# A change to a kernel

A Trainium2 kernel in raw Bass. Each change is traced through the code before it is run; then its result is given, and at the end why.

## The inputs

From the reference program:

~~~python
D_MODEL = 2048
BATCH = 1
SEQ = 256
DEPTH = 1
GRID_W = 64
CTX_LEN = 256
EPS = 1e-6
MLA_HEADS = 8
MLA_NOPE = 128
MLA_ROPE = 64
MLA_V = 128
MLA_Q_RANK = 512
MLA_KV_RANK = 512
MLA_SCALE = (MLA_NOPE + MLA_ROPE) ** -0.5
ROPE_BASE = 10000.0
NA_HEADS = 4
NA_HEAD_DIM = 128
NA_KH = 8
NA_KW = 16
NA_SCALE = NA_HEAD_DIM ** -0.5
FN_GROUPS = 4
FN_CH = 128
MLA_WIDTH = MLA_HEADS * MLA_V
NA_WIDTH = NA_HEADS * NA_HEAD_DIM
FN_WIDTH = FN_GROUPS * FN_CH
MIX_WIDTH = MLA_WIDTH + NA_WIDTH + FN_WIDTH
IN_SPLITS = (MLA_Q_RANK, MLA_KV_RANK, MLA_ROPE, NA_WIDTH, NA_WIDTH, NA_WIDTH, FN_WIDTH)
IN_COLS = sum(IN_SPLITS)
D_FF = 5632
CONV_W = 3
Q_BLOCK = 128
HEAD_DIM = 64
A_Q_HEADS = 16
A_KV_HEADS = 4
A_GROUP = A_Q_HEADS // A_KV_HEADS
WINDOW = 128
B_HEADS = 16
BLOCK = 128
D_FF_2 = ((8 * D_MODEL // 3 + 255) // 256) * 256
A_Q_W = A_Q_HEADS * HEAD_DIM
A_KV_W = A_KV_HEADS * HEAD_DIM
B_W = B_HEADS * HEAD_DIM
IN_WIDTH = sum(IN_SPLITS_2)
_drawn_inputs = setup_inputs
def setup_inputs(seed=0):
    out = dict(first_inputs(seed))
    for name, value in second_inputs(seed + 1).items():
        if name != "x":
            out[name + "_2"] = value
    return out
def setup_inputs(seed=0):
    import zlib
    import numpy as np
    out = dict(_drawn_inputs(seed))
    spreads = {}
    factors = {'g_attn': 7.577,
     'g_ffn': 3.292,
     'g_q': 8.0,
     'g_kv': 8.0,
     'na_rpb': 8.0,
     'conv_b': 4.058,
     'norm_mix_g_2': 5.144,
     'sink_logits_2': 17.777,
     'norm_ffn_g_2': 4.065,
     'norm_final_g_2': 7.653}
    for name, (base, spread) in spreads.items():
        noise = np.random.default_rng([zlib.crc32(name.encode()), seed]).standard_normal(out[name].shape)
        drawn = base * np.exp(spread * noise) if base else spread * noise
        out[name] = __import__('jax').numpy.asarray(drawn.astype(out[name].dtype))
    for name, factor in factors.items():
        out[name] = (out[name] * factor).astype(out[name].dtype)
    return out
~~~

## The kernel

This version passes the check below. Parts that the changes do not touch are left out, as marked.

~~~python
from contextlib import ExitStack
import numpy as np
import concourse.bass as bass
from concourse import mybir
F32 = mybir.dt.float32
F32R = mybir.dt.float32r
ALU = mybir.AluOpType
ACT = mybir.ActivationFunctionType
AX_X = mybir.AxisListType.X
P = 128
D = 2048
T = 256
KT = D // P
FF = 5632
FT = FF // P
R = 4
LEAD = R
CH = 1024
GW = 512
CPG = KT // 2
EPS = 1e-6
BIG = 1e30
MLA_H, NOPE, ROPE, VD, RANK = 8, 128, 64, 128, 512
RT = RANK // P
MLA_SCALE = (NOPE + ROPE) ** -0.5
NA_H, NA_ROWS, GRID_W, NA_KH, NA_KW = 4, 4, 64, 8, 16
# ... lines 27 to 36 left out
for _name, _n in (("c", KT), ("c_ctx", KT), ("b_mod", 6 * KT), ("g_attn", KT), ("g_ffn", KT),
                  ("g_q", RT), ("g_kv", RT), ("conv_w", 3 * 2 * FT), ("conv_b", 2 * FT),
                  ("g_final", KT), ("g_mix2", KT), ("g_ffn2", KT), ("g_final2", KT),
                  ("sink", 2 * A_H), ("eps", 1)):
# ... lines 41 to 47 left out
BASE = {}
N_CHUNKS = 0
for _s, _g, _n in STAGES:
    BASE[_s] = N_CHUNKS
# ... lines 52 to 54 left out
for _s, _k in (("ckv", 2), ("qn", 1), ("kn", 2), ("vn", 2), ("f", 1), ("ukv", 2)):
    for _i in range(CPG):
        EXTRA[BASE[_s] + _i] = _k
ATT_EXTRA = 16
for _i in range(R, 28):
# ... lines 60 to 63 left out
    for _ in range(EXTRA.get(_c, 0) + (ATT_EXTRA if _c == BASE["out"] + R - 1 else 0)):
# ... lines 65 to 69 left out
SUMS = {}
N_SUMS = 0
for _s, _n in (("cq", 4), ("ckv", 8), ("kr", 2), ("qn", 4), ("kn", 8), ("uq", 12), ("ukv", 16),
               ("out", 16), ("up", 88), ("down", 16), ("qa", 8), ("kva", 2), ("qkb", 16),
               ("gates", 32), ("bra", 16), ("brb", 16), ("out2", 16), ("up2", 88), ("down2", 16)):
    SUMS[_s] = N_SUMS
# ... lines 76 to 78 left out
for _s, _n in (("vn", 4), ("f", 2), ("ukv", 16), ("kva", 2), ("vb", 4)):
    ROWS[_s] = N_ROWS
    N_ROWS += _n
NORM = {}
# ... lines 83 to 90 stand in the diff
    f = np.float32
    n = ROPE // 4
    freqs = (f(10000.0) ** (-np.arange(n, dtype=f) / f(n))).astype(f)
    pos = np.arange(T)
# ... lines 95 to 129 left out
def two_blocks(nc, xT, ctxT, vecs_d, w_mod, w_in, w_uq, w_ukv, rpb, w_fnet, w_out, w_up, w_down,
               w_in2, w_bra, w_brb, w_out2, w_up2, w_down2,
               base_tab, rope_tab, dft_tab, na_mask, stick_tab, dist_tab, outT):
    ctx = ExitStack()
    with ctx:
        def sem(name):
            return ctx.enter_context(nc.semaphore(name))
        top = [-(-nc.sbuf_base // 32) * 32]
        def place(name, shape, dt=F32, at=None):
            size = 4 * int(np.prod(shape[1:]))
            if at is None:
                at = top[0]
                top[0] += -(-size // 32) * 32
            assert at + size <= nc.sbuf_usable_end, (name, at + size - nc.sbuf_usable_end)
            return nc.alloc_sbuf_tensor_at(name, shape, dt, offset=at), at
        raw, _ = place("raw", [P, R, CH])
        hi, _ = place("hi", [P, R, CH], F32R)
        lo, _ = place("lo", [P, R, CH], F32R)
        x, _ = place("x", [P, KT, T])
        pair, _ = place("pair", [P, KT, 2, T], F32R)
        tmp, tmp_at = place("tmp", [P, 4, T])
        base, _ = place("base", [P, 2 * P + 2])
        ident, ones, pick = base[:, 0:P], base[:, P:2 * P], base[0:4, 2 * P:2 * P + 2]
        vecs, _ = place("vecs", [P, NV])
        mod, _ = place("mod", [P, 2, 6 * KT])
        csil, _ = place("csil", [P, KT, 2])
        csplit, _ = place("csplit", [P, KT, 4], F32R)
        gain, _ = place("gain", [P, 3, KT])
        std, _ = place("std", [P, T])
        rinv, _ = place("rinv", [P, 2, T])
        small, _ = place("small", [P, 8 * 24])
        rope, rope_at = place("rope", [P, 2 * T + P])
        cos, sin, rot = rope[:, 0:T], rope[:, T:2 * T], rope[:, 2 * T:2 * T + P]
        reg = top[0]
        K1 = 1024
        ctxpair, _ = place("ctxpair", [P, KT, 2, T], F32R, reg)
        cq, _ = place("cq", [P, RT, T], at=reg + 32 * K1)
        mrows, _ = place("mrows", [P, 2, GW], at=reg + 32 * K1)
        ckv, _ = place("ckv", [P, RT, 2, T], at=reg + 36 * K1)
        cqn, _ = place("cqn", [P, RT, 2, T], F32R, reg + 44 * K1)
        ckvn, _ = place("ckvn", [P, 2, RT, 2, T], F32R, reg + 52 * K1)
        kre, _ = place("kre", [P, 2, T], at=reg + 68 * K1)
        kro, _ = place("kro", [P, 2, T], at=reg + 70 * K1)
        qn, _ = place("qn", [P, NA_H, T], at=reg + 72 * K1)
        kn, _ = place("kn", [P, NA_H, 2, T], at=reg + 76 * K1)
        vn, _ = place("vn", [P, 4, GW], at=reg + 84 * K1)
        f_sb, _ = place("f_sb", [P, 2, GW], at=reg + 92 * K1)
        ctx_x, _ = place("ctx_x", [P, KT, T], at=reg + 76 * K1)
        dft, _ = place("dft", [P, 4 * T + 2 * P], at=reg)
        wfn, _ = place("wfn", [P, FN_G, P], at=reg + 5 * K1)
        uv, _ = place("uv", [P, FN_G, 2 * T], at=reg + 7 * K1)
        spec, _ = place("spec", [P, FN_G, T], at=reg + 15 * K1)
        knope, _ = place("knope", [P, MLA_H, 2, T], at=reg)
        v_sb, _ = place("v_sb", [P, 4, MLA_H * VD], at=reg + 16 * K1)
        qnope, _ = place("qnope", [P, MLA_H, T], at=reg + 32 * K1)
        qrope, _ = place("qrope", [P, MLA_H // 2, T], at=reg + 40 * K1)
        prob, _ = place("prob", [P, 2, 2, 2 * T], at=reg + 44 * K1)
        probT, _ = place("probT", [P, 2, 4, T], at=reg + 52 * K1)
# ... lines 188 to 193 stand in the diff
        ka, _ = place("ka", [P, 2, T], at=reg + 8 * K1)
        va, _ = place("va", [P, 2, A_KV * HD], at=reg + 10 * K1)
        qkb, _ = place("qkb", [P, 2 * PAIRS, T], at=reg + 12 * K1)
        vb, _ = place("vb", [P, 2, B_H * HD], at=reg + 28 * K1)
        gates, _ = place("gates", [P, 2 * KT, T], at=reg + 36 * K1)
        W3 = 3 * P
        sa, _ = place("sa", [P, 2, 2, W3], at=reg + 68 * K1)
        saT, _ = place("saT", [P, 2, 2, W3], at=reg + 74 * K1)
        sp_, _ = place("sp_", [P, 2, 2, W3], at=reg + 80 * K1)
        zb, _ = place("zb", [P, 3, 2, W3], at=reg + 86 * K1)
        lnb, _ = place("lnb", [P, 2, W3], at=tmp_at)
        dist, _ = place("dist", [P, 2 * P], at=tmp_at + 3 * K1)
        stick, _ = place("stick", [P, 4 * P], at=rope_at)
        pair2, _ = place("pair2", [P, KT, 2, T], F32R, reg)
        ps = ctx.enter_context(nc.psum_tensor("ps", [P, 8, 512], F32))
        def vec(name, i=0, n=1, it=None, per=0):
            o = VEC[name][0] + i
            if it is None:
                return vecs[:, o:o + n]
            return vecs[:, bass.ds(it * per + o, n)]
# ... lines 214 to 216 left out
        mod_rows, mod_turned, hi_ready, lo_ready, weights_used = sem("mod_rows"), sem("mod_turned"), sem("hi_ready"), sem("lo_ready"), sem("weights_used")
        sums_ready, rows_copied = sem("sums_ready"), sem("rows_copied")
        csplit_hi, csplit_lo = sem("csplit_hi"), sem("csplit_lo")
        extra_used, mod_sum, late_mod, x_again = sem("extra_used"), sem("mod_sum"), sem("late_mod"), sem("x_again")
        silu_c, mod_ready, gain_ready = sem("silu_c"), sem("mod_ready"), sem("gain_ready")
        sq_ready, sq_used, std_ready, rinv_ready = sem("sq_ready"), sem("sq_used"), sem("std_ready"), sem("rinv_ready")
        scaled, norm_hi, norm_lo = sem("scaled"), sem("norm_hi"), sem("norm_lo")
# ... lines 224 to 229 left out
        exps, recips, probs = sem("exps"), sem("recips"), sem("probs")
        flipped, flips_copied, mixed = sem("flipped"), sem("flips_copied"), sem("mixed")
        bias_masked = sem("bias_masked")
        resid = sem("resid")
        centre, sides, silu_done, prod = sem("centre"), sem("sides"), sem("silu_done"), sem("prod")
        hid_hi, hid_lo = sem("hid_hi"), sem("hid_lo")
        tmp_read, qb_scaled, gated, merged = (sem("tmp_read"), sem("qb_scaled"),
                                                         sem("gated"), sem("merged"))
        m_hi, m_lo = sem("m_hi"), sem("m_lo")
        sw_scores, sw_biased, sw_max, sw_neg = sem("sw_scores"), sem("sw_biased"), sem("sw_max"), sem("sw_neg")
        sw_exps, sw_sum, sw_probs, sw_flip, sw_flipc = (sem("sw_exps"), sem("sw_sum"), sem("sw_probs"),
                                                       sem("sw_flip"), sem("sw_flipc"))
# ... lines 242 to 247 stand in the diff
        def slot(c):
            return position(c) % R
        def load(e, p, dst, src, it=None, per=0):
            prev = p - R
            if prev >= len(SEQ):
                e.wait_ge(lo_ready, plus(prev - N_EXTRA + 1, it, per))
            elif prev >= 0:
                kind, i = SEQ[prev]
                if kind == "weights":
                    e.wait_ge(lo_ready, plus(i + 1, it, per))
# ... lines 258 to 264 left out
        def pieces(c, *parts):
            r = raw[:, slot(c), :]
            ds = [p[:, c % R, :] for p in parts]
            if BASE["kr"] <= c < BASE["kr"] + 2:
                src = r[:, 0:CH // 2].rearrange("p (k n) -> p k n", n=ROPE)
                ds = [d.rearrange("p (k j n) -> p k j n", j=2, n=ROPE) for d in ds]
                return [[d[:, :, j] for d in ds] + [src] for j in range(2)]
            if BASE["uq"] <= c < BASE["ukv"]:
                n = 2 * 2 * (NOPE + ROPE)
                src = r[:, 0:n].rearrange("p (k m n) -> p k m n", k=2, m=2)
# ... lines 275 to 282 left out
        def split_hi(e, a, b, it=None, per=0):
            for c in range(a, min(b, N_CHUNKS)):
                e.wait_ge(landed[slot(c)], plus(16 * (position(c) // R + 1), it, 16 * per // R))
                if c >= R:
                    e.wait_ge(weights_used, plus(c - R + 1, it, per))
                for h, r in pieces(c, hi):
                    m = e.activation(h, r, ACT.Copy)
                m.then_inc(hi_ready, 1)
        def split_lo(e, a, b, it=None, per=0):
            for c in range(a, min(b, N_CHUNKS)):
                e.wait_ge(hi_ready, plus(c + 1, it, per))
                for l, h, r in pieces(c, lo, hi):
                    m = e.tensor_tensor(l, r, h.bitcast(F32), ALU.subtract)
                m.then_inc(lo_ready, 1)
                if EXTRA.get(c, 0):
                    i = SEQ[position(c) + 1][1]
                    accumulate(e, i, i + EXTRA[c])
# ... lines 300 to 332 left out
        def group(e, c0, n_chunks, kpc, w, jobs, it=None, per=0, need=None):
# ... lines 334 to 426 left out
        def _(e):
# ... lines 428 to 436 left out
            for r in range(NA_ROWS):
                a0 = NA_KH - 1 - r
                src = rpb[:, :, a0:a0 + NA_ROWS, :].rearrange("w h a c -> w h (a c)")
# ... lines 440 to 444 left out
        def squares(e, name, src, bank_free=None):
            t0, s0, idx, n = NORM[name]
            if name not in ("x", "ctx"):
                e.wait_ge(norm_lo, sum(NORM[q][3] for q in PAIRED if NORM[q][2] < idx))
            for s in range(n // 2):
                if s0 + s >= 2:
                    e.wait_ge(sq_used, s0 + s - 1)
                e.activation(tmp[:, 2 * ((s0 + s) % 2):2 * ((s0 + s) % 2) + 2, :], src(2 * s), ACT.Square)\
                    .then_inc(sq_ready, 1)
            e.wait_ge(sq_used, s0 + n // 2)
            if idx >= 1:
                e.wait_ge(rinv_ready, idx)
            e.activation(std[:], ps[:, STAT[name], 0:T], ACT.Sqrt, bias=vec("eps"), scale=1.0 / (n * P))\
                .then_inc(std_ready, 1)
        STAT = {"x": 2, "ctx": 3, "cq": 0, "ckv": 5, "ckvc": 6, "ffn": 0, "fin": 0, "mix2": 1, "ffn2": 0, "fin2": 0}
        def stats(e, name):
            t0, s0, idx, n = NORM[name]
            for s in range(n // 2):
                e.wait_ge(sq_ready, s0 + s + 1)
                for k in range(2):
# ... lines 465 to 470 stand in the diff
            e.reciprocal(rinv[:, slot, :], std[:]).then_inc(rinv_ready, 1)
            e.wait_ge(rinv_ready, idx + 1)
        def norm_scale(e, name, t, src, g, slot=0, out=None):
            n = NORM[name][0] + t
            if out is None:
                out = tmp[:, t % 4, :]
            e.scalar_tensor_tensor(out=out, in0=src, scalar=g, in1=rinv[:, slot, :], op0=ALU.mult, op1=ALU.mult)\
                .then_inc(scaled, 1)
        PAIRED = {}
        _n = 0
        for _s in ("x", "ctx", "cq", "ckv", "ckvc", "ffn", "mix2", "ffn2"):
# ... lines 482 to 489 left out
        def norm_lo_part(e, name, t, dst, shift=None):
            e.wait_ge(norm_hi, PAIRED[name] + t + 1)
            h = dst(t)[:, 0, :].bitcast(F32)
            if shift is None:
                e.tensor_tensor(dst(t)[:, 1, :], tmp[:, t % 4, :], h, ALU.subtract).then_inc(norm_lo, 1)
            else:
                e.scalar_tensor_tensor(out=dst(t)[:, 1, :], in0=tmp[:, t % 4, :], scalar=shift(t), in1=h,
                                       op0=ALU.add, op1=ALU.subtract).then_inc(norm_lo, 1)
        def norm_apply(e, name, src, g, dst, shift=None, slot=0, after=None):
            n = NORM[name][3]
            for t in range(n + 2):
                if t < n:
                    if t >= 4:
                        e.wait_ge(norm_lo, PAIRED[name] + t - 3)
                    norm_scale(e, name, t, src(t), g(t), slot)
                if t >= 2:
                    norm_lo_part(e, name, t - 2, dst, shift)
                if after is not None:
                    after(t)
        SH1, SC1, GT1, SH2, SC2, GT2 = (KT * i for i in range(6))
        def modv(which, off, t, n=1):
            return mod[:, which, off + t:off + t + n]
        SRC = {
            "x": (lambda t: x[:, t, :], lambda t: gain[:, 0, t:t + 1], lambda t: pair[:, t], lambda t: modv(0, SH1, t)),
            "ctx": (lambda t: ctx_x[:, t, :], lambda t: gain[:, 1, t:t + 1], lambda t: ctxpair[:, t],
                    lambda t: modv(1, SH1, t)),
            "cq": (lambda t: cq[:, t, :], lambda t: vec("g_q", t), lambda t: cqn[:, t], None),
            "ckv": (lambda t: ckv[:, t, 0, :], lambda t: vec("g_kv", t), lambda t: ckvn[:, 0, t], None),
# ... lines 518 to 522 left out
        def sq_src(v):
            return lambda t: v[:, t:t + 2, :]
        RES = {"out": 0, "down": 16, "out2": 32, "down2": 48}
        @block.scalar
        def _(e):
            e.wait_ge(s_vecs, 16)
            for v, name in enumerate(("c", "c_ctx")):
                e.activation(csil[:, :, v], vec(name, 0, KT), ACT.Silu).then_inc(silu_c, 1)
# ... lines 531 to 533 left out
            for g in range(8):
                split_hi(e, LEAD + g * CPG, LEAD + (g + 1) * CPG)
                e.wait_ge(weights_used, (g + 1) * CPG)
                if g >= 2:
                    e.wait_ge(mod_turned, g - 1)
# ... lines 539 to 548 stand in the diff
                split_hi(e, BASE["cq"] + LEAD + i, BASE["cq"] + LEAD + i + 1)
                for t in (2 * i, 2 * i + 1):
                    e.wait_ge(scaled, e_ctx + t + 1)
                    e.activation(ctxpair[:, t, 0, :], tmp[:, t % 4, :], ACT.Identity, bias=modv(1, SH1, t))\
                        .then_inc(norm_hi, 1)
            def upto(a, stage, n):
                b = BASE[stage] + n + LEAD
                split_hi(e, a, b)
                return b
            at = BASE["cq"] + LEAD + CPG
            at = upto(at, "ckv", CPG)
            e.wait_ge(sums_ready, SUMS["cq"] + 4)
# ... lines 561 to 591 left out
            for i in range(HEADS + 2):
# ... lines 593 to 601 left out
                if i < HEADS:
                    for t in range(2):
# ... lines 604 to 607 left out
                        src = ps[:, 2 * (i % 2) + t, :] if i < MLA_H else prob[:, i % 2, t, :]
                        e.activation(prob[:, i % 2, t, :], src, ACT.Exp, bias=small[:, 24 + n:25 + n],
                                     scale=MLA_SCALE if i < MLA_H else 1.0,
                                     accum_out=small[:, 48 + n:49 + n]).then_inc(exps, 1)
                if i >= 2:
                    h = i - 2
# ... lines 614 to 655 stand in the diff
                split_hi(e, b, b + CPG)
                for m in range(4):
                    e.wait_ge(sums_ready, SUMS["qa"] + 4 * g + m + 1)
                    e.activation(qa[:, 4 * g + m, :], tmp[:, m, :], ACT.Copy, scale=HD ** -0.5).then_inc(tmp_read, 1)
            b = BASE["kva"] + LEAD
            split_hi(e, b, b + CPG)
            e.wait_ge(weights_used, BASE["kva"] + CPG)
# ... lines 663 to 685 left out
            for i in range(PAIRS + 2):
# ... lines 687 to 703 left out
                if i < PAIRS:
# ... lines 705 to 707 left out
                    for h in range(2):
                        for b_ in range(2):
                            q = slice(0, P) if b_ == 0 else slice(P, W3)
                            k = 2 * h + b_
                            e.activation(sa[:, i % 2, h, q], sa[:, i % 2, h, q], ACT.Exp,
                                         bias=small[:, 136 + k:137 + k],
# ... lines 714 to 723 left out
            for g in range(4):
                b = BASE["brb"] + g * 4 + LEAD
                split_hi(e, b, b + 4)
                for m in range(4):
# ... lines 728 to 755 stand in the diff
                                vec("b_mod", o, 4).unsqueeze(1).to_broadcast([P, 2, 4]), ALU.add)\
                    .then_inc(mod_ready, 1)
                if g == 3:
# ... lines 759 to 765 left out
            src, g_, dst, shift = SRC["x"]
            norm_apply(e, "x", src, g_, dst, shift)
            src, g_, dst, shift = SRC["ctx"]
# ... lines 769 to 775 left out
            def upto(a, stage, n):
                b = BASE[stage] + n + LEAD
                split_lo(e, a, b)
                return b
            def sum_out(bank, out):
                e.tensor_reduce(out, ps[:, bank, :].rearrange("p (s t) -> p t s", s=2), AX_X, ALU.add)\
                    .then_inc(sums_ready, 1)
# ... lines 783 to 853 left out
            for i in range(HEADS + 2):
# ... lines 855 to 887 left out
                if i < HEADS:
                    for t in range(2):
# ... lines 890 to 894 left out
                        e.tensor_scalar(pb, pb, small[:, 72 + n:73 + n], None, ALU.mult).then_inc(probs, 1)
                if i < 8:
                    accumulate(e, 80 + 2 * i, 82 + 2 * i)
            late_bias(e, 2, 8, 12, 2)
            e.wait_ge(late_mod, 2)
# ... lines 900 to 907 stand in the diff
                        gv = None if gt is None else modv(0, gt, t)
                    else:
                        xt = x[:, bass.ds(it * per_t + t, 1), :].rearrange("p a t -> p (a t)")
                        gv = None if gt is None else mod[:, 0, bass.ds(it * per_t + gt + t, 1)]
# ... lines 912 to 986 stand in the diff
                e.wait_ge(weights_used, BASE["qa"] + (g + 1) * CPG)
                if g:
                    e.wait_ge(tmp_read, 4)
# ... lines 990 to 993 left out
            e.wait_ge(weights_used, BASE["kva"] + CPG)
# ... lines 995 to 1073 left out
            for br, stage in enumerate(("bra", "brb")):
                for g in range(4):
# ... lines 1076 to 1082 left out
                    for m in range(4):
                        t = 16 * br + 4 * g + m
                        e.wait_ge(sums_ready, SUMS[stage] + 4 * g + m + 1)
                        e.tensor_tensor(gates[:, t, :], gates[:, t, :], tmp[:, m, :], ALU.mult).then_inc(gated, 1)
                    if br:
                        for m in range(4):
                            t = 4 * g + m
                            e.wait_ge(gated, 16 + t + 1)
                            e.tensor_tensor(gates[:, t, :], gates[:, t, :], gates[:, 16 + t, :], ALU.add)\
                                .then_inc(merged, 1)
                        for m in range(4):
                            t = 4 * g + m
# ... lines 1095 to 1113 stand in the diff
        @block.tensor
        def _(e):
            e.wait_ge(s_tabs, 32)
            e.wait_ge(csplit_lo, 1)
# ... lines 1118 to 1125 left out
            for g in range(8):
# ... lines 1127 to 1129 left out
                def between(kt):
                    if kt == 0 and g >= 2:
                        e.wait_ge(mod_rows, g - 1)
                    if kt == 8 and g >= 1:
# ... lines 1134 to 1142 stand in the diff
                    for m in range(n):
                        for bk, act in zip(banks, acts):
                            r = features(e, bk + m, whi[:, m * P:(m + 1) * P], wlo[:, m * P:(m + 1) * P], act(kt),
                                         first, last)
                    return r
                return jobs
# ... lines 1149 to 1152 left out
            def normed(name):
                return lambda kt: e.wait_ge(norm_lo, PAIRED[name] + kt + 1)
# ... lines 1155 to 1278 left out
            e.wait_ge(o_lo, FN_G + HEADS)
            e.wait_ge(late_mod, 2)
            for g in range(4):
# ... lines 1282 to 1290 stand in the diff
                e.wait_ge(norm_lo, PAIRED[name] + KT)
                with e.Fori(0, 11) as j:
                    for g in range(2):
                        e.wait_ge(sums_ready, plus(SUMS[s_up] - 4 + 4 * g, j, 8))
                        group(e, BASE[s_up] + g * CPG, CPG, 2, GW, wide([4 * g], [px]), j, 2 * CPG)
                e.wait_ge(hid_lo, 44 * (n_ffn + 1))
                with e.Fori(0, 2) as j:
                    for g in range(2):
                        e.wait_ge(sums_ready, plus(SUMS[s_down] - 4 + 4 * g, j, 8))
                        group(e, BASE[s_down] + g * FT // 2, FT // 2, 2, GW,
# ... lines 1301 to 1308 stand in the diff
            e.wait_ge(sums_ready, SUMS["qa"] + 4)
            def kva_jobs(kt, whi, wlo, first, last):
                for m in range(2):
# ... lines 1312 to 1317 left out
            e.wait_ge(sums_ready, SUMS["kva"] + 2)
# ... lines 1319 to 1406 left out
            for br, stage in enumerate(("bra", "brb")):
                for g in range(4):
                    if br or g >= 2:
                        e.wait_ge(sums_ready, SUMS[stage] + 4 * (g - 1))
                    group(e, BASE[stage] + 4 * g, 4, 2, GW, wide([4 * (g % 2)], [lambda kt: pair[:, 8 * br + kt]]))
            e.wait_ge(m_lo, KT)
            with e.Fori(0, 2) as j:
# ... lines 1414 to 1423 stand in the diff
def toeplitz(rpb):
    wide = np.zeros(rpb.shape[:2] + (2 * GRID_W - 1,), rpb.dtype)
    o = GRID_W - NA_KW
# ... lines 1427 to 1473 left out
~~~

## The check

Each version is built for the chip and then run in the instruction-level simulator with its race detector on. The run must end, and the outputs must be finite and agree with the reference within bounds. A version can fail by a data race, a semaphore race, a deadlock, NaN or inf, wrong values, a read of memory that it has not written, or a refusal by the build. The simulator fills memory that was never written with NaN and refuses most reads of bytes that still belong to an earlier tile. The race detector takes semaphore waits and drains, with what follows from them, as order. Queue order serves between TensorE's matmuls and transposes, except in the row-tile case below; on another engine it does not order a compute instruction's write after an earlier compute instruction's read, whatever the distance. It also counts as data races, when nothing orders them, two engines on one PSUM bank and 32-partition quadrant, reads included; two matmuls from different row tiles of one tiling mode into one bank and quadrant; and two Pool instructions in which different Q7 cores both read or both write the same 16 partitions, the cores being counted from each operand's start partition. A wait on an engine's compute instruction covers its earlier compute instructions. Most reads of SBUF or PSUM bytes last written under another tensor's name are refused, padding included.

## Change 1, to the kernel above

~~~diff
--- before.py
+++ after.py
@@ -83,8 +83,8 @@
 _t = 0
 for _i, (_s, _n) in enumerate((("x", KT), ("ctx", KT), ("cq", RT), ("ckv", RT), ("ckvc", RT),
                                ("ffn", KT), ("fin", KT), ("mix2", KT), ("ffn2", KT), ("fin2", KT))):
-    NORM[_s] = (_t, _t // 2, _i, _n)
-    _t += _n
+    NORM[_s] = (_t, {"cq": 0, "ckv": RT // 2, "ckvc": RT}.get(_s), _i, _n)
+    _t += 0 if _s == "fin" else _n
 def plus(base, it, per):
     return base if it is None else it * per + base
 def host_tables():
@@ -188,6 +188,8 @@
         bias, _ = place("bias", [P, NA_H, 2, T], at=reg + 60 * K1)
         late, _ = place("late", [P, 4, GW], at=reg + 80 * K1)
         hid, _ = place("hid", [P, FT, 2, T], F32R, reg)
+        sq_acc, _ = place("sq_acc", [P, 2, 2, T], at=reg + 88 * K1)
+        sq_slot, _ = place("sq_slot", [P, 2, 2, T], at=reg + 92 * K1)
         gate, _ = place("gate", [P, 4, T], at=reg + 88 * K1)
         val, _ = place("val", [P, 4, T], at=reg + 92 * K1)
         qa, _ = place("qa", [P, PAIRS, T], at=reg)
@@ -242,6 +244,8 @@
         sb_z, sb_zb, sb_ln, sb_sp, sb_suffix, sb_d, sb_a = (sem("sb_z"), sem("sb_zb"), sem("sb_ln"), sem("sb_sp"),
                                                            sem("sb_suffix"), sem("sb_d"), sem("sb_a"))
         sb_step = sem("sb_step")
+        sq_piece, sq_added, sq_sum, mix_ms, x_between = (sem("sq_piece"), sem("sq_added"), sem("sq_sum"), sem("mix_ms"),
+                                                         sem("x_between"))
         mixed2, o2_hi, o2_lo = sem("mixed2"), sem("o2_hi"), sem("o2_lo")
         stored = sem("stored")
         block = ctx.enter_context(nc.Block())
@@ -465,6 +469,34 @@
                     last = e.matmul(ps[:, STAT[name], 0:T], ones, tmp[:, 2 * ((s0 + s) % 2) + k, :],
                                     start=(s == 0 and k == 0), stop=(s == n // 2 - 1 and k == 1))
                 last.then_inc(sq_used, 1)
+        SQ = {"x": 0, "ctx": 8, "ffn": 16, "fin": 24, "ffn2": 40, "fin2": 48}
+        def square(e, n, src, scale=None):
+            if n >= 2:
+                e.wait_ge(sq_added, n - 1)
+            if scale is None:
+                e.activation(sq_slot[:, n % 2], src, ACT.Square).then_inc(sq_piece, 1)
+            else:
+                e.activation(sq_slot[:, n % 2, 0], src[:, 0], ACT.Square, scale=scale[:, 0:1])
+                e.activation(sq_slot[:, n % 2, 1], src[:, 1], ACT.Square, scale=scale[:, 1:2]).then_inc(sq_piece, 1)
+        def add_square(e, n, acc, first, apart=1):
+            e.wait_ge(sq_piece, n + 1)
+            if first:
+                e.tensor_copy(acc, sq_slot[:, n % 2]).then_inc(sq_added, 1)
+            else:
+                e.wait_ge(sq_added, n + 1 - apart)
+                e.tensor_tensor(acc, acc, sq_slot[:, n % 2], ALU.add).then_inc(sq_added, 1)
+        def sum_squares(e, n, acc, bank):
+            e.wait_ge(sq_added, n)
+            for k in range(2):
+                m = e.matmul(ps[:, bank, 0:T], ones, acc[:, k, :], start=(k == 0), stop=(k == 1))
+            m.then_inc(sq_sum, 1)
+        def root(e, name):
+            t0, s0, idx, n = NORM[name]
+            e.wait_ge(sq_sum, {"x": 1, "ctx": 2, "ffn": 3, "fin": 4, "ffn2": 6, "fin2": 7}[name])
+            if idx >= 1:
+                e.wait_ge(rinv_ready, idx)
+            e.activation(std[:], ps[:, STAT[name], 0:T], ACT.Sqrt, bias=vec("eps"), scale=1.0 / (n * P))\
+                .then_inc(std_ready, 1)
         def inv_rms(e, name, slot=0):
             idx = NORM[name][2]
             e.wait_ge(std_ready, idx + 1)
@@ -539,10 +571,14 @@
                 e.activation(mrows[0:4, g % 2, :], ps[0:4, g % 2, :], ACT.Copy).then_inc(mod_rows, 1)
                 if g == 0:
                     e.wait_ge(s_x, 16)
-                    squares(e, "x", sq_src(x))
+                    for s in range(8):
+                        square(e, SQ["x"] + s, x[:, 2 * s:2 * s + 2, :])
+                    root(e, "x")
                 if g == 2:
                     e.wait_ge(s_ctx, 16)
-                    squares(e, "ctx", sq_src(ctx_x))
+                    for s in range(8):
+                        square(e, SQ["ctx"] + s, ctx_x[:, 2 * s:2 * s + 2, :])
+                    root(e, "ctx")
             norm_hi_part(e, "x", SRC["x"][2], SRC["x"][3])
             e_ctx = NORM["ctx"][0]
             for i in range(CPG):
@@ -614,42 +650,69 @@
                     e.wait_ge(mixed, h + 1)
                     e.activation(pair[:, h, 0, :], ps[:, 6 + h % 2, 0:T], ACT.Copy).then_inc(o_hi, 1)
             for g in range(4):
-                at = upto(at, "out", (g + 1) * CPG)
-            e.wait_ge(resid, RES["out"] + 16)
-            e.wait_ge(mod_sum, 3)
-            squares(e, "ffn", sq_src(x))
+                at = upto(at, "out", min((g + 1) * CPG + CPG, 4 * CPG))
+                for i in range(2):
+                    e.wait_ge(resid, RES["out"] + 4 * g + 2 * i + 2)
+                    square(e, SQ["ffn"] + 2 * g + i, x[:, 4 * g + 2 * i:4 * g + 2 * i + 2, :])
+            root(e, "ffn")
             norm_hi_part(e, "ffn", SRC["ffn"][2], SRC["ffn"][3])
             def ffn(s_up, s_down, n_ffn, conv):
                 b = BASE[s_up]
+                split_hi(e, b + LEAD, b + LEAD + CPG)
                 with e.Fori(0, 11) as j:
-                    def tile_acts(group, buf):
-                        for m in range(4):
-                            e.wait_ge(sums_ready, plus(SUMS[s_up] + 4 * group + m + 1, j, 8))
-                            if conv:
-                                e.activation(buf[:, m, :], tmp[:, m, :], ACT.Identity,
-                                             bias=vec("conv_b", FT * group + m, 1, j, 4),
-                                             scale=vec("conv_w", 2 * FT + FT * group + m, 1, j, 4)).then_inc(centre, 1)
-                            elif group == 0:
-                                e.activation(gate[:, m, :], tmp[:, m, :], ACT.Silu).then_inc(silu_done, 1)
-                    split_hi(e, b + LEAD, b + LEAD + CPG, j, 2 * CPG)
-                    tile_acts(0, gate)
-                    if conv:
-                        for m in range(4):
-                            e.wait_ge(sides, plus(2 * m + 2, j, 16))
-                            e.activation(gate[:, m, :], gate[:, m, :], ACT.Silu).then_inc(silu_done, 1)
-                    split_hi(e, b + LEAD + CPG, b + LEAD + 2 * CPG, j, 2 * CPG)
-                    tile_acts(1, val)
-                    for m in range(4):
+                    def centre_tap(group, buf, m):
+                        e.activation(buf[:, m, :], tmp[:, m, :], ACT.Identity,
+                                     bias=vec("conv_b", FT * group + m, 1, j, 4),
+                                     scale=vec("conv_w", 2 * FT + FT * group + m, 1, j, 4)).then_inc(centre, 1)
+                    def hidden(m):
                         e.wait_ge(prod, plus(44 * n_ffn + m + 1, j, 4))
                         e.activation(hid[:, bass.ds(j * 4 + m, 1), 0, :].rearrange("p a t -> p (a t)"), val[:, m, :],
                                      ACT.Copy).then_inc(hid_hi, 1)
-                b = BASE[s_down] + LEAD
-                split_hi(e, b, b + 2 * FT)
+                    for m in range(4):
+                        c = b + LEAD + CPG + 2 * m
+                        split_hi(e, c, c + 2, j, 2 * CPG)
+                        e.wait_ge(sums_ready, plus(SUMS[s_up] + m + 1, j, 8))
+                        if conv:
+                            centre_tap(0, gate, m)
+                        else:
+                            e.activation(gate[:, m, :], tmp[:, m, :], ACT.Silu).then_inc(silu_done, 1)
+                    for m in range(4):
+                        c = b + LEAD + 2 * CPG + 2 * m
+                        split_hi(e, c, c + 2, j, 2 * CPG)
+                        if conv:
+                            e.wait_ge(sides, plus(2 * m + 2, j, 16))
+                            e.activation(gate[:, m, :], gate[:, m, :], ACT.Silu).then_inc(silu_done, 1)
+                            e.wait_ge(sums_ready, plus(SUMS[s_up] + 4 + m + 1, j, 8))
+                            centre_tap(1, val, m)
+                        if m >= 2:
+                            hidden(m - 2)
+                    hidden(2)
+                    hidden(3)
+            def resid_squares(stage, g, n):
+                for i in range(2):
+                    e.wait_ge(resid, RES[stage] + 4 * g + 2 * i + 2)
+                    square(e, n + 2 * g + i, x[:, 4 * g + 2 * i:4 * g + 2 * i + 2, :])
+            def down_splits(stage, norm):
+                at = BASE[stage] + LEAD + CPG
+                end = BASE[stage] + 4 * (FT // 2) + LEAD
+                for g in range(4):
+                    e_g = BASE[stage] + (g + 1) * (FT // 2) + LEAD
+                    to = min(e_g + CPG, end)
+                    split_hi(e, at, to)
+                    at = to
+                    if norm != "fin":
+                        resid_squares(stage, g, SQ[norm] )
+                        continue
+                    for i in range(2):
+                        e.wait_ge(resid, RES[stage] + 4 * g + 2 * i + 2)
+                        t = 4 * g + 2 * i
+                        square(e, SQ[norm] + 2 * (2 * g + i), x[:, t:t + 2, :])
+                        square(e, SQ[norm] + 2 * (2 * g + i) + 1, x[:, t:t + 2, :], vec("g_final", t, 2))
             ffn("up", "down", 0, True)
-            e.wait_ge(resid, RES["down"] + 16)
-            squares(e, "fin", sq_src(x))
-            e.wait_ge(scaled, NORM["fin"][0] + KT)
-            squares(e, "mix2", sq_src(x))
+            down_splits("down", "fin")
+            root(e, "fin")
+            e.wait_ge(mix_ms, 2)
+            e.activation(std[:], rinv[:, 1, :], ACT.Sqrt, bias=vec("eps")).then_inc(std_ready, 1)
             norm_hi_part(e, "mix2", SRC["mix2"][2])
             for g in range(2):
                 b = BASE["qa"] + g * CPG + LEAD
@@ -728,28 +791,31 @@
                     t = 4 * g + m
                     e.wait_ge(merged, t + 1)
                     e.activation(pair2[:, t, 0, :], gates[:, t, :], ACT.Copy).then_inc(m_hi, 1)
-            b = BASE["out2"] + LEAD
-            with e.Fori(0, 2) as j:
-                split_hi(e, b, b + 2 * CPG, j, 2 * CPG)
-            e.wait_ge(resid, RES["out2"] + 16)
-            squares(e, "ffn2", sq_src(x))
+            at = BASE["out2"] + LEAD
+            for g in range(4):
+                at = upto(at, "out2", min((g + 2) * CPG, 4 * CPG))
+                resid_squares("out2", g, SQ["ffn2"])
+            root(e, "ffn2")
             norm_hi_part(e, "ffn2", SRC["ffn2"][2])
             ffn("up2", "down2", 1, False)
-            e.wait_ge(resid, RES["down2"] + 16)
-            squares(e, "fin2", sq_src(x))
+            down_splits("down2", "fin2")
+            root(e, "fin2")
         @block.vector
         def _(e):
             e.wait_ge(s_vecs, 16)
             e.wait_ge(csplit_hi, 1)
             e.tensor_tensor(csplit[:, :, 2:4], csil[:], csplit[:, :, 0:2].bitcast(F32), ALU.subtract)\
                 .then_inc(csplit_lo, 1)
-            split_lo(e, 0, LEAD + 4)
+            split_lo(e, 0, LEAD)
             for g in range(8):
-                split_lo(e, LEAD + 4 + g * CPG, min(LEAD + 4 + (g + 1) * CPG, BASE["cq"] + LEAD))
-                if g == 1:
-                    inv_rms(e, "x", 0)
-                if g == 3:
-                    inv_rms(e, "ctx", 1)
+                split_lo(e, LEAD + g * CPG + (4 if g else 0), LEAD + (g + 1) * CPG)
+                if g in (0, 2):
+                    name = "x" if g == 0 else "ctx"
+                    for s in range(8):
+                        add_square(e, SQ[name] + s, tmp[:, 0:2, :], s == 0)
+                    inv_rms(e, name, g // 2)
+                if g < 7:
+                    split_lo(e, LEAD + (g + 1) * CPG, LEAD + (g + 1) * CPG + 4)
                 e.wait_ge(mod_turned, g + 1)
                 o = (KT + 4 * g) % (2 * KT)
                 e.tensor_tensor(mod[:, :, o:o + 4], ps[:, 4 + g % 2, 0:8].rearrange("p (m v) -> p v m", v=2),
@@ -900,8 +966,8 @@
             e.scalar_tensor_tensor(out=gain[:, 2, :], in0=mod[:, 0, SC2:SC2 + KT], scalar=1.0,
                                    in1=vec("g_ffn", 0, KT), op0=ALU.add, op1=ALU.mult).then_inc(gain_ready, 1)
             e.wait_ge(gain_ready, 3)
-            def residual(stage, g, gt, it=None, per_t=0, bank=None):
-                for m in range(4):
+            def residual(stage, g, gt, it=None, per_t=0, tiles=range(4)):
+                for m in tiles:
                     t = 4 * g + m
                     if it is None:
                         xt = x[:, t, :]
@@ -912,75 +978,114 @@
                     e.wait_ge(sums_ready, plus(SUMS[stage] + t + 1, it, per_t))
                     e.scalar_tensor_tensor(out=xt, in0=tmp[:, m, :], scalar=1.0 if gv is None else gv, in1=xt,
                                            op0=ALU.mult, op1=ALU.add).then_inc(resid, 1)
-            for g in range(4):
-                at = upto(at, "out", (g + 1) * CPG)
-                e.wait_ge(weights_used, BASE["out"] + (g + 1) * CPG)
-                for m in range(4):
-                    sum_out(4 * (g % 2) + m, tmp[:, m, :])
-                if g == 0:
-                    e.wait_ge(x_again, 16)
-                residual("out", g, GT1)
+            def onto_x(at, stage, size, gt, end, squared):
+                b = BASE[stage]
+                for g in range(4):
+                    split_lo(e, at, b + (g + 1) * size + LEAD)
+                    at = max(at, b + (g + 1) * size + LEAD)
+                    e.wait_ge(weights_used, b + (g + 1) * size)
+                    if stage == "out" and g == 0:
+                        e.wait_ge(x_again, 16)
+                    for m in range(4):
+                        if g:
+                            e.wait_ge(resid, RES[stage] + 4 * (g - 1) + m + 1)
+                        sum_out(4 * (g % 2) + m, tmp[:, m, :])
+                        if m:
+                            residual(stage, g, gt, tiles=[m - 1])
+                        split_lo(e, at, min(at + 2, end))
+                        at = min(at + 2, end)
+                    residual(stage, g, gt, tiles=[3])
+                    squared(g)
+                return at
+            def squared(name):
+                def add(g):
+                    for i in range(2):
+                        add_square(e, SQ[name] + 2 * g + i, sq_acc[:, 0], g == 0 and i == 0)
+                return add
+            at = onto_x(at, "out", CPG, GT1, BASE["up"] + LEAD, squared("ffn"))
             late_bias(e, 3, 12, 16, 2)
             e.wait_ge(late_mod, 3)
-            e.wait_ge(resid, RES["out"] + 16)
             inv_rms(e, "ffn")
             norm_apply(e, "ffn", *SRC["ffn"])
-            def ffn(s_up, s_down, n_ffn, conv, gt):
+            def ffn(s_up, s_down, n_ffn, conv, gt, then):
                 b, u = BASE[s_up], SUMS[s_up]
+                split_lo(e, b + LEAD, b + LEAD + CPG)
                 with e.Fori(0, 11) as j:
-                    def taps(group, buf, first):
-                        for m in range(4):
-                            e.wait_ge(centre, plus(4 * group + m + 1, j, 8))
-                            e.scalar_tensor_tensor(out=buf[:, m, 1:T], in0=tmp[:, m, 0:T - 1],
-                                                   scalar=vec("conv_w", FT * group + m, 1, j, 4),
-                                                   in1=buf[:, m, 1:T], op0=ALU.mult, op1=ALU.add).then_inc(sides, 1)
-                            e.wait_ge(sides, plus(first + 2 * m + 1, j, 16))
-                            e.scalar_tensor_tensor(out=buf[:, m, 0:T - 1], in0=tmp[:, m, 1:T],
-                                                   scalar=vec("conv_w", 4 * FT + FT * group + m, 1, j, 4),
-                                                   in1=buf[:, m, 0:T - 1], op0=ALU.mult, op1=ALU.add)\
-                                .then_inc(sides, 1)
-                    split_lo(e, b + LEAD, b + LEAD + CPG, j, 2 * CPG)
-                    e.wait_ge(weights_used, plus(b + CPG, j, 2 * CPG))
-                    for m in range(4):
-                        sum_out(m, tmp[:, m, :])
-                    if conv:
-                        taps(0, gate, 0)
-                    split_lo(e, b + LEAD + CPG, b + LEAD + 2 * CPG, j, 2 * CPG)
-                    e.wait_ge(weights_used, plus(b + 2 * CPG, j, 2 * CPG))
-                    if conv:
-                        e.wait_ge(silu_done, plus(4, j, 4))
-                    else:
-                        e.wait_ge(silu_done, plus(44 * n_ffn + 4, j, 4))
-                    for m in range(4):
-                        sum_out(4 + m, tmp[:, m, :])
-                    if conv:
-                        taps(1, val, 8)
-                        e.wait_ge(sides, plus(16, j, 16))
-                    else:
-                        e.wait_ge(sums_ready, plus(u + 8, j, 8))
-                    for m in range(4):
+                    def taps(group, buf, m):
+                        e.wait_ge(centre, plus(4 * group + m + 1, j, 8))
+                        e.scalar_tensor_tensor(out=buf[:, m, 1:T], in0=tmp[:, m, 0:T - 1],
+                                               scalar=vec("conv_w", FT * group + m, 1, j, 4),
+                                               in1=buf[:, m, 1:T], op0=ALU.mult, op1=ALU.add).then_inc(sides, 1)
+                        e.wait_ge(sides, plus(8 * group + 2 * m + 1, j, 16))
+                        e.scalar_tensor_tensor(out=buf[:, m, 0:T - 1], in0=tmp[:, m, 1:T],
+                                               scalar=vec("conv_w", 4 * FT + FT * group + m, 1, j, 4),
+                                               in1=buf[:, m, 0:T - 1], op0=ALU.mult, op1=ALU.add)\
+                            .then_inc(sides, 1)
+                    def product(m):
+                        if conv:
+                            taps(1, val, m)
+                            e.wait_ge(sides, plus(8 + 2 * m + 2, j, 16))
+                            e.wait_ge(silu_done, plus(m + 1, j, 4))
+                        else:
+                            e.wait_ge(sums_ready, plus(u + 4 + m + 1, j, 8))
                         e.tensor_tensor(val[:, m, :], val[:, m, :] if conv else tmp[:, m, :], gate[:, m, :],
                                         ALU.mult).then_inc(prod, 1)
-                    for m in range(4):
+                    def hidden_low(m):
                         e.wait_ge(hid_hi, plus(44 * n_ffn + m + 1, j, 4))
                         hv = hid[:, bass.ds(j * 4 + m, 1), :, :].rearrange("p a s t -> p (a s) t")
                         e.tensor_tensor(hv[:, 1, :], val[:, m, :], hv[:, 0, :].bitcast(F32), ALU.subtract)\
                             .then_inc(hid_lo, 1)
-                b = BASE[s_down]
-                for g in range(4):
-                    split_lo(e, b + LEAD + g * FT // 2, b + LEAD + (g + 1) * FT // 2)
-                    e.wait_ge(weights_used, b + (g + 1) * FT // 2)
+                    e.wait_ge(weights_used, plus(b + CPG, j, 2 * CPG))
                     for m in range(4):
-                        sum_out(4 * (g % 2) + m, tmp[:, m, :])
-                    residual(s_down, g, gt)
-            ffn("up", "down", 0, True, GT2)
-            e.wait_ge(resid, RES["down"] + 16)
+                        sum_out(m, tmp[:, m, :])
+                        if conv and m:
+                            taps(0, gate, m - 1)
+                        c = b + LEAD + CPG + 2 * m
+                        split_lo(e, c, c + 2, j, 2 * CPG)
+                    if conv:
+                        taps(0, gate, 3)
+                        e.wait_ge(sides, plus(8, j, 16))
+                    e.wait_ge(weights_used, plus(b + 2 * CPG, j, 2 * CPG))
+                    for m in range(4):
+                        if not conv:
+                            e.wait_ge(silu_done, plus(44 * n_ffn + m + 1, j, 4))
+                        sum_out(4 + m, tmp[:, m, :])
+                        if m:
+                            product(m - 1)
+                        if m == 3:
+                            hidden_low(0)
+                        c = b + LEAD + 2 * CPG + 2 * m
+                        split_lo(e, c, c + 2, j, 2 * CPG)
+                    product(3)
+                    for m in (1, 2, 3):
+                        hidden_low(m)
+                onto_x(BASE[s_down] + LEAD + CPG, s_down, FT // 2, gt, BASE[s_down] + 4 * (FT // 2) + LEAD, then)
+            def squared_twice(g):
+                for i in range(4):
+                    add_square(e, SQ["fin"] + 4 * g + i, sq_acc[:, i % 2], g == 0 and i < 2, 2)
+            ffn("up", "down", 0, True, GT2, squared_twice)
             inv_rms(e, "fin")
-            for t in range(KT):
-                norm_scale(e, "fin", t, x[:, t, :], vec("g_final", t), out=x[:, t, :])
-            e.wait_ge(scaled, NORM["fin"][0] + KT)
-            inv_rms(e, "mix2")
-            norm_apply(e, "mix2", SRC["mix2"][0], SRC["mix2"][1], SRC["mix2"][2])
+            e.tensor_tensor(rinv[:, 1, :], rinv[:, 0, :], rinv[:, 0, :], ALU.mult).then_inc(mix_ms, 1)
+            e.wait_ge(mix_ms, 1)
+            e.wait_ge(sq_sum, 5)
+            e.scalar_tensor_tensor(out=rinv[:, 1, :], in0=ps[:, STAT["mix2"], 0:T], scalar=1.0 / D, in1=rinv[:, 1, :],
+                                   op0=ALU.mult, op1=ALU.mult).then_inc(mix_ms, 1)
+            def block1_out(t):
+                e.scalar_tensor_tensor(out=x[:, t, :], in0=x[:, t, :], scalar=vec("g_final", t), in1=rinv[:, 0, :],
+                                       op0=ALU.mult, op1=ALU.mult).then_inc(x_between, 1)
+            for t in range(4):
+                block1_out(t)
+            inv_rms(e, "mix2", 1)
+            for t in range(KT + 2):
+                if t + 4 < KT:
+                    block1_out(t + 4)
+                if t < KT:
+                    if t >= 4:
+                        e.wait_ge(norm_lo, PAIRED["mix2"] + t - 3)
+                    e.wait_ge(x_between, t + 1)
+                    norm_scale(e, "mix2", t, x[:, t, :], vec("g_mix2", t), 1)
+                if t >= 2:
+                    norm_lo_part(e, "mix2", t - 2, SRC["mix2"][2])
             for g in range(2):
                 b = BASE["qa"] + g * CPG + LEAD
                 split_lo(e, b, b + CPG)
@@ -1095,19 +1200,10 @@
                             e.wait_ge(m_hi, t + 1)
                             e.tensor_tensor(pair2[:, t, 1, :], gates[:, t, :], pair2[:, t, 0, :].bitcast(F32),
                                             ALU.subtract).then_inc(m_lo, 1)
-            b = BASE["out2"]
-            with e.Fori(0, 2) as j:
-                for g in range(2):
-                    split_lo(e, b + LEAD + g * CPG, b + LEAD + (g + 1) * CPG, j, 2 * CPG)
-                    e.wait_ge(weights_used, plus(b + (g + 1) * CPG, j, 2 * CPG))
-                    for m in range(4):
-                        sum_out(4 * g + m, tmp[:, m, :])
-                    residual("out2", g, None, j, 8)
-            e.wait_ge(resid, RES["out2"] + 16)
+            onto_x(BASE["out2"] + LEAD, "out2", CPG, None, BASE["up2"] + LEAD, squared("ffn2"))
             inv_rms(e, "ffn2")
             norm_apply(e, "ffn2", SRC["ffn2"][0], SRC["ffn2"][1], SRC["ffn2"][2])
-            ffn("up2", "down2", 1, False, None)
-            e.wait_ge(resid, RES["down2"] + 16)
+            ffn("up2", "down2", 1, False, None, squared("fin2"))
             inv_rms(e, "fin2")
             for t in range(KT):
                 norm_scale(e, "fin2", t, x[:, t, :], vec("g_final2", t), out=x[:, t, :])
@@ -1134,9 +1230,9 @@
                         turn_mod(g - 1)
                 group(e, g * CPG, CPG, 2, GW, mod_jobs, need=between)
                 if g == 0:
-                    stats(e, "x")
+                    sum_squares(e, 8, tmp[:, 0:2, :], STAT["x"])
                 if g == 2:
-                    stats(e, "ctx")
+                    sum_squares(e, 16, tmp[:, 0:2, :], STAT["ctx"])
             turn_mod(7)
             def wide(banks, acts, n=4):
                 def jobs(kt, whi, wlo, first, last):
@@ -1282,9 +1378,9 @@
                 if g >= 2:
                     e.wait_ge(sums_ready, SUMS["out"] + 4 * (g - 1))
                 group(e, BASE["out"] + g * CPG, CPG, 2, GW, wide([4 * (g % 2)], [px]))
+            e.wait_ge(sums_ready, SUMS["out"] + 12)
             late_sums(e, 12, 16, 2)
-            e.wait_ge(sums_ready, SUMS["out"] + 16)
-            stats(e, "ffn")
+            sum_squares(e, 24, sq_acc[:, 0], STAT["ffn"])
             e.wait_ge(late_mod, 3)
             def ffn(s_up, s_down, n_ffn, name, stat_no):
                 e.wait_ge(std_ready, stat_no)
@@ -1301,8 +1397,8 @@
                               wide([4 * g], [lambda kt: hid[:, kt]]), j, FT)
                 e.wait_ge(sums_ready, SUMS[s_down] + 16)
             ffn("up", "down", 0, "ffn", NORM["ffn"][2] + 1)
-            stats(e, "fin")
-            stats(e, "mix2")
+            sum_squares(e, 40, sq_acc[:, 0], STAT["fin"])
+            sum_squares(e, 40, sq_acc[:, 1], STAT["mix2"])
             e.wait_ge(norm_lo, PAIRED["mix2"] + KT)
             for g in range(2):
                 group(e, BASE["qa"] + g * CPG, CPG, 2, GW, wide([4 * g], [px]))
@@ -1414,10 +1510,9 @@
                 for g in range(2):
                     e.wait_ge(sums_ready, plus(SUMS["out2"] - 4 + 4 * g, j, 8))
                     group(e, BASE["out2"] + g * CPG, CPG, 2, GW, wide([4 * g], [lambda kt: pair2[:, kt]]), j, 2 * CPG)
-            e.wait_ge(sums_ready, SUMS["out2"] + 16)
-            stats(e, "ffn2")
+            sum_squares(e, 48, sq_acc[:, 0], STAT["ffn2"])
             ffn("up2", "down2", 1, "ffn2", NORM["ffn2"][2] + 1)
-            stats(e, "fin2")
+            sum_squares(e, 56, sq_acc[:, 0], STAT["fin2"])
 _ORDER = ("xT", "ctxT", "vecs", "w_mod", "w_in", "w_uq", "w_ukv", "rpb", "w_fnet", "w_out", "w_up", "w_down",
           "w_in2", "w_bra", "w_brb", "w_out2", "w_up2", "w_down2",
           "base_tab", "rope_tab", "dft_tab", "na_mask", "stick_tab", "dist_tab")
~~~

### Trace

1. Hunks in order.
- `NORM`: `s0` kept only for cq/ckv/ckvc (0, 2, 4); "fin" adds nothing to `_t`.
- New `sq_acc` (reg+88K, 4 KiB) and `sq_slot` (reg+92K, 4 KiB), over `gate`/`val`; five new semaphores.
- Helpers `square`, `add_square`, `sum_squares`, `root`.
- Scalar: x/ctx squares, "out" squares per group, ffn loop skewed, `down_splits`, mix2 root from `rinv[:, 1]`, out2 unrolled.
- Vector: mod loop split order, `onto_x`, ffn loop skewed, `block1_out`, mix2 loop.
- Tensor: `sum_squares` for `stats`, a wait on `SUMS["out"] + 12`, some `SUMS + 16` waits dropped.

2. Numbering. Pieces: x 0-7, ctx 8-15, ffn 16-23, fin 24-39, ffn2 40-47, fin2 48-55. `sum_squares` waits on 8, 16, 24, 40, 40, 48, 56; `sq_sum` reaches 1, 2, 3, 4, 5, 6, 7; `root` uses 1, 2, 3, 4, 6, 7 and vector waits for 5. All agree. `scaled`: ffn starts at 44, mix2 at 60 because `block1_out` increments `x_between` instead, ffn2 at 76, fin2 at 92. The old cq start of 16 and the new 0 have the same parity of halves.

3. Does cq overwrite `tmp` early, now that s=0,1 skip the `sq_used` wait? `squares` first waits `norm_lo` for x and ctx (32), which follows every read of `tmp` by those norms and the tensor read of ctx sums. Safe.

4. Bytes. `hid` is 44*2*256*4 = 88 KiB and ends where `sq_acc` begins; `ctx_x` is 76-92K, so `sq_slot` is clear of it; `late` is 80-88K. `sq_acc` over `vn`, `gate` or `zb` is first filled by `tensor_copy`, and `sq_slot` by Square, under their own names. The copy into `sq_acc` over `gate` after down waits `sq_piece`, which follows `resid`, later than vector's last gate read. When scalar refills `gate`, `root` has waited `sq_sum`, so tensor has read the accumulator.

5. Slot reuse: piece n waits `sq_added >= n-1`, so n-2 is consumed. In fin, `apart` is 2: piece 26 waits for 25 adds, so add 24 into `sq_acc[:, 0]` is done. Plain pieces are even and scaled ones odd, matching `i % 2`. The first half of a scaled piece has no increment, but a wait on the second covers it.

6. Mod phase, possible cycle. Vector g=0 splits 4-11, adds x squares, waits std. Scalar needs weights 8 (lo 8, present), squares, then `root` on `sq_sum` 1; tensor gives it after group 0. Then vector splits 12-15 before `mod_turned` 1, and turn 0 comes at kt=8, chunk 12. Scalar's 12-19 need weights 16, so lo 16, present. g=2: vector splits 24-27, whose last needs weights 24, and 20-23 went before the wait on turn 2. g=7 ends at 68 = cq+LEAD. No cycle. The stats banks are 2 and 3; mod uses 0/1 and 4/5.

7. "out" stage. Scalar g=0 splits to out+20 before waiting `resid`; vector splits to 12, waits weights 8, then two per m up to 20. Chunk 19 needs weights 16, so chunk 15's lo, done at m=1. Middle: g=1 reaches 28. Last: g=2 reaches 36, g=3 adds none. Down: to 26 then 34; 48/56; 70/78; 92. Scalar has the same limits 34, 56, 78, 92. down2 is cut by `N_CHUNKS`. Out2 repeats 20, 28, 36, 36. These meet.

8. Is `tmp[m]` rewritten by `sum_out` while `residual` reads? For g>0 the line `e.wait_ge(resid, RES[stage] + 4 * (g - 1) + m + 1)` orders it. For g=0 of down, weights 22 imply lo chunks 12-21, split after the last product. For out2, tensor waited `m_lo`.

9. Skewed ffn loop, same hazard across the back edge. `weights_used` for the next group 0 needs only relative chunk 23, split at m=1 after `product(0)`; that leaves `tmp[1..3]` reads by `product(1..3)` uncovered. Is another wait there? `hidden_low(3)` waits `hid_hi` of 4j+4, and scalar's `hidden(3)` waited `prod` 4j+4. So all reads are finished before the next `sum_out`. The first-to-second half is closed by `sides` 8 (taps waited `centre`) or by `silu_done` m+1.

10. `gate` and `val` across trips: scalar's writes follow `sums_ready` of the new trip, which covers vector's product and `hidden_low`; scalar's own reads of `val` were awaited through `hid_hi`. In the second block, vector's write to `val` waits `sums_ready`, incremented after the old reads.

11. Cycle in the loop. First half: scalar m=3 needs weights 16, so chunk 15's lo, from vector m=1, which needs only centre 1. Second half: scalar m=2 splits 24,25, needing weights 22; chunk 21's lo comes at vector m=0. Vector's `hidden_low(0)` at m=3 needs `hidden(0)`, issued by scalar at m=2 after `sum_out(6)` and prod 1. Scalar m=3 splits 26,27 need weights 24, chunk 23 from m=1. `hidden(3)` waits `product(3)`, after those splits' hi exists. At j=10 the last chunk is up+187 = down+11, where `onto_x` and `down_splits` resume at down+12. Prologue 4-11 needs weights 8, lo 4-7 precede. It moves.

12. Banks. `late_sums` on bank 2 and sums on bank 0 come after `SUMS["out"] + 12`, so group 2's banks 0-3 are read; vector's g=3 reads are banks 4-7. The dropped +16 wait for ffn2 is implied by `sq_added` 48. The body of `late_sums` is left out. Scalar's dropped `mod_sum` 3 wait: `root` on `sq_sum` 3 follows `late_sums` in tensor order, and the squares before it touch 92-96K, not `late`; the shift is read after `scaled`, past `late_mod` 3.

13. mix2 values: mean square of x*g*r is r²·Σ(gx)²/D. Vector forms r², waits `mix_ms` 1 and `sq_sum` 5, multiplies by bank 1 over D with one PSUM input, legal. Scalar takes the root with eps after `mix_ms` 2, so `std` is already free of the fin reciprocal. The reciprocal rewrites `rinv[:, 1]` after `std_ready`. `x_between` t+1 orders the read of x; `norm_lo` t-3 frees `tmp`. Scalar's square reads of x ended before, through `sq_piece`.

14. Weighing: no open fault. The riskiest access is the next trip's `sum_out` into `tmp[1..3]`, closed by `hidden_low(3)` waiting `hid_hi`. The remaining risk lies in left-out users of `NORM` and in `late_sums`. A pass is forecast.

Verdict before the run: it passes the check (chance of passing: 85 in 100).

### Result

The version deadlocked.

~~~text
DeadlockException: Deadlock detected!
simulate(): machine quiescent with 7 timeline(s) still parked — deadlock:
  Core 0: PE waits for DVE, DVE waits for ACT, ACT waits for PE.
  The program has branches, so an instruction said to be still to come may never run.
  Core 0: PE is stuck at I-12541 (RegisterMove, just after kernel.py:355): hid_lo (Sem163) is 40 and must be >= 44. DVE I-7236 (TensorTensor, kernel.py:1036) adds 1 on each pass of its loop, and DVE is stuck in that loop at I-7130; 7 more instructions would add to it.
  Core 0: DVE is stuck at I-7130 (TensorTensor, kernel.py:299): hi_ready (Sem114) is 342 and must be >= 343. ACT I-3258 (Activation, kernel.py:293) adds 1 on each pass of its loop, and ACT is stuck in that loop at I-3370; 331 more instructions would add to it.
  Core 0: ACT is stuck at I-3370 (Activation, kernel.py:293): weights_used (Sem116) is 338 and must be >= 339. PE I-12570 (Matmult, kernel.py:355) would add 1, but comes 19 instructions after I-12541, where PE is stuck; 223 more instructions would add to it.
  Core 0: PL is stuck at I-2273 (DMACopy, kernel.py:448): weights_used (Sem116) is 338 and must be >= 498. PE I-12570 (Matmult, kernel.py:355) would add 1, but comes 19 instructions after I-12541, where PE is stuck; 223 more instructions would add to it.
  Core 0: SP is stuck at I-17151 (FusedRegOps, just before kernel.py:264): lo_ready (Sem115) is 342 and must be >= 343. DVE I-7006 (TensorTensor, kernel.py:299) adds 1 on each pass of its loop, and DVE is stuck in that loop at I-7130; 331 more instructions would add to it.
~~~

## Trying a fix

The stuck tensor wait is `e.wait_ge(hid_lo, 44 * (n_ffn + 1))`: `hid_lo` is 40, so ten of the eleven `up` trips have finished. `weights_used` 338 ends `up`, so chunk 338 is the first of `down`. In the last trip the skewed second half splits chunks 342 to 349, which are down+4 to down+11. Scalar's split of 342 needs `weights_used` 339, a `down` group; tensor withholds it until `hid_lo` is 44; vector's `hidden_low` calls come after its own split of 342, which needs `hi_ready` 343. The changed ranges from `b + LEAD + 2 * CPG + 2 * m` close this ring, which step 11 misses. Tensor must start `down` on finished tiles. A wait per `kt` in group 0 supplies that for both blocks and keeps the skew.

~~~diff
--- before.py
+++ after.py
@@ -1390,10 +1390,10 @@
                         e.wait_ge(sums_ready, plus(SUMS[s_up] - 4 + 4 * g, j, 8))
                         group(e, BASE[s_up] + g * CPG, CPG, 2, GW, wide([4 * g], [px]), j, 2 * CPG)
-                e.wait_ge(hid_lo, 44 * (n_ffn + 1))
                 with e.Fori(0, 2) as j:
                     for g in range(2):
                         e.wait_ge(sums_ready, plus(SUMS[s_down] - 4 + 4 * g, j, 8))
                         group(e, BASE[s_down] + g * FT // 2, FT // 2, 2, GW,
-                              wide([4 * g], [lambda kt: hid[:, kt]]), j, FT)
+                              wide([4 * g], [lambda kt: hid[:, kt]]), j, FT,
+                              need=(lambda kt: e.wait_ge(hid_lo, 44 * n_ffn + kt + 1)) if g == 0 else None)
                 e.wait_ge(sums_ready, SUMS[s_down] + 16)
             ffn("up", "down", 0, "ffn", NORM["ffn"][2] + 1)
~~~

The last trip needs at most down+8 groups, hence tiles 0 to 15, while 40 are finished. In group 0 only chunks 20 and 21 need the last four. Banks 0 to 3 are free by the existing `sums_ready` wait, and group 1 waits for all `up` sums. The left-out body of `group` likely calls `need` before each `kt`, as `between` and `normed` suggest. The main risk is a fault in the later mix2 or second-block code, which the deadlock hid. Chance of passing: 77 in 100.

The patched version passed the check.

The run confirms that the cycle is gone and that no second fault showed in the simulator; the patched version was not run on a chip. The patch cures the fault in both blocks, because `ffn` serves both, though neither use was tested alone. It keeps the skewed splits. What the last trip needs is the use of the first eight `down` chunks, all in group 0, and not "down+8 groups". That `need` is called before each `kt` was a guess at the left-out body of `group`.

## Why change 1 failed

The wait before a matmul group may ask only for work that the splitting engines can finish before they need that group. The split of chunk c waits for the use of chunk c-R, by `e.wait_ge(weights_used, plus(c - R + 1, it, per))`. Before the change the last trip's splits ended at `down` chunk 3, whose R-th predecessor is the last `up` chunk. So the single wait for all of `hid_lo` was safe there.

A chip would hang too: the Trainium skill's page on debugging hangs names unsatisfiable semaphore waits as a cause.

The trace in hindsight. Step 11 went wrong. It reasoned on relative chunks ("scalar m=2 splits 24,25, needing weights 22") and, for each such weights count, checked only that the lo parts existed. It did not ask which tensor group uses relative chunks 16 to 23. In a middle trip that is the next trip's `up` group, which waits on `sums_ready`. At j=10 it is the `down` group, behind a `hid_lo` wait that the kernel listing prints and change 1 leaves as it was. The step noted "At j=10 the last chunk is up+187 = down+11" yet closed with "It moves."

The earliest failing split, m=0 with relative chunk 20 needing weights 17, was not examined for its user. Step 14 carries the error on with "no open fault" and looks for the remaining risk in `NORM` and `late_sums`. The old loop's second half ended at relative chunk 19; the change moved the splits CPG = 8 chunks ahead. The patched version keeps that move and relaxes the wait instead.

To carry over. When a change splits weights further ahead inside a loop, take every kind of trip, the last one included, name the matmul group that must use chunk c-R, and check that the waits before that group do not depend on work the splitting engines issue after the split.
